# A change to a kernel

A Trainium2 kernel in raw Bass. Each change is traced through the code before it is run; then its result is given, and at the end why.

## The inputs

From the reference program:

~~~python
D_MODEL = 1024
BATCH = 1
SEQ = 256
DEPTH = 2
CHUNK = 64
Q_BLOCK = 128
MEM_LEN = 256
A_HEADS = 8
A_HEAD_DIM = 64
A_LEFT_CHUNKS = 8
A_BAND = (A_LEFT_CHUNKS + 1) * CHUNK
A_REL_MIN = -(CHUNK - 1)
A_REL_MAX = 256
A_REL_SIZE = A_REL_MAX - A_REL_MIN + 1
B_HEADS = 8
B_Q_LORA = 384
B_KV_LORA = 256
B_NOPE = 64
B_ROPE = 32
B_V = 64
ROPE_BASE = 10000.0
C_HEADS = 8
C_HEAD_DIM = 64
N_BRANCHES = 3
BRANCH_WIDTH = 512
A_COLS = 3 * A_HEADS * A_HEAD_DIM
B_COLS = B_Q_LORA + B_KV_LORA + B_ROPE
C_COLS = 3 * C_HEADS * C_HEAD_DIM
GATE_COLS = N_BRANCHES * D_MODEL
IN_COLS = A_COLS + B_COLS + C_COLS + C_HEADS + GATE_COLS
XA_HEADS = 4
XA_HEAD_DIM = 128
FFN_HIDDEN = ((8 * D_MODEL // 3 + 255) // 256) * 256
LN_EPS = 1e-5
RMS_EPS = 1e-6
CTX_LEN = 256
GRID_W = 64
A_WIDTH = 512
A_GROUPS = 4
CHUNK_2 = 128
B_QK_DIM = 64
B_V_DIM = 2 * B_QK_DIM
B_WIDTH = B_HEADS * B_V_DIM
QK_COLS = 2 * B_HEADS * B_QK_DIM
ROPE_THETA = 10000.0
C_WIDTH = 512
CONV_W = 3
N_BRANCH = 3
A_U = 0
def setup_inputs(seed=0):
    out = dict(first_inputs(seed))
    for name, value in second_inputs(seed + 1).items():
        if name != "x":
            out[name + "_2"] = value
    return out
def setup_inputs(seed=0):
    import zlib
    import numpy as np
    out = dict(_drawn_inputs(seed))
    spreads = {}
    factors = {'b_gate': 8.0,
     'b_q_norm': 8.0,
     'b_kv_norm': 8.0,
     'norm1_g_2': 4.497,
     'norm2_g_2': 18.791,
     'sgu_ln_g_2': 49.944,
     'sgu_b_2': 49.648,
     'q_norm_g_2': 29.551,
     'k_norm_g_2': 34.774,
     'lam_q1_2': 3.299,
     'lam_k1_2': 200.0,
     'lam_q2_2': 6.346,
     'lam_k2_2': 200.0,
     'subln_g_2': 200.0,
     'ffn_conv_b_2': 20.447}
    for name, (base, spread) in spreads.items():
        noise = np.random.default_rng([zlib.crc32(name.encode()), seed]).standard_normal(out[name].shape)
        drawn = base * np.exp(spread * noise) if base else spread * noise
        out[name] = __import__('jax').numpy.asarray(drawn.astype(out[name].dtype))
    for name, factor in factors.items():
        out[name] = (out[name] * factor).astype(out[name].dtype)
    return out
~~~

## The kernel

This version passes the check below. Parts that the changes do not touch are left out, as marked.

~~~python
from collections import Counter
from contextlib import ExitStack
import numpy as np
import concourse.bass as bass
from concourse import mybir
F32, F32R, I32, BF16 = mybir.dt.float32, mybir.dt.float32r, mybir.dt.int32, mybir.dt.bfloat16
ALU, ACT, AX = mybir.AluOpType, mybir.ActivationFunctionType, mybir.AxisListType
P, D, T, L = 128, 1024, 256, 2
KD = D // P
CH = 512
SLOTS, RAWS, UNIT = 4, 7, 1024
FFN = 2816
# ... lines 13 to 19 left out
QL, KVL, NH = 384, 256, 8
# ... lines 21 to 23 left out
P1 = dict(ln_mix_g=0, ln_mix_b=8, ln_xa_g=16, ln_xa_b=24, ln_ffn_g=32, ln_ffn_b=40, b_gate=48, q_norm=72, kv_norm=75, forget=77)
NP1 = 78
# ... lines 26 to 37 left out
XK, XV, XQ, LNSQ = 0, 4, 8, 16
LATB = 11
HALVES, QUARTERS, TILES = (0, 4), (0, 2, 4, 6), tuple(range(8))
# ... lines 41 to 52 left out
def ffn_units(chunk, unit, gu, down):
# ... lines 54 to 64 left out
    for j in (NCH - 2, NCH - 1):
        gate_up(j)
    for j in (NCH - 3, NCH - 2):
        down_pair(j)
# ... lines 69 to 75 stand in the diff
        for u in range(4):
            tile_units(w, c + u * P)
    def tile_units(w, c):
        plain.add(len(units))
        unit(w, [(k, c) for k in range(KD)], P)
    def between_heads(dense, w):
        left = iter(dense)
# ... lines 83 to 99 left out
        for half in range(2):
            unit(w, [(kn - 2, half * CH), (kn - 1, half * CH)], CH)
    paired = {n: v[n].reshape(L, D, 2, NCH, 256).swapaxes(2, 3).reshape(L, D, 2 * FFN) for n in ("ffn_w_gu", "ffn_up_2")}
    for l in range(L):
# ... lines 104 to 130 left out
        out(v["w_mix_out"][l], KD)
        first = len(units)
        for j in range(2):
            chunk(v["xa_w_kv"][l], j * CH)
        chunk(v["xa_w_q"][l], 0)
# ... lines 136 to 144 stand in the diff
        qk = w[:, QK_COL:V_COL].reshape(D, 2, 2, NH, 64).swapaxes(2, 3)[..., ROTATED].reshape(D, V_COL - QK_COL)
        return np.concatenate([w[:, :QK_COL], qk, w[:, V_COL:]], -1)
    def second(l):
        w_in = by_heads(v["w_in_2"][l])
# ... lines 149 to 163 left out
        out(v["w_out_2"][l], KD)
        ffn_units(chunk, unit, paired["ffn_up_2"][l], v["ffn_down_2"][l])
    second(0)
    for c in range(4, 8):
# ... lines 168 to 173 stand in the diff
        self.seen = Counter()
    def next(self, sem, n=1, view=""):
        self.seen[(sem.name, view)] += n
        return self.seen[(sem.name, view)]
    def ahead(self, sem, n=1, view=""):
        return self.seen[(sem.name, view)] + n
    def skip(self, sem, n=1, view=""):
# ... lines 181 to 184 left out
def advance(steps, n):
    for _ in range(n):
        next(steps)
def build(nc, a, split, n_first):
    n_units = len(split)
    order = np.cumsum([0] + split).tolist()
    with ExitStack() as ctx:
# ... lines 192 to 194 left out
        in_hi, in_lo = sb("in_hi", KD * T, F32R), sb("in_lo", KD * T, F32R)
# ... lines 196 to 201 left out
        probs = sb("probs", 4 * CH)
        ytok = sb("ytok", 4 * T)
        c1, c2 = sb("c1", NC1), sb("c2", NC2 + 4)
        rope_t = sb("rope_t", T)
        par1_all, par2_all = sb("par1_all", L * NP1), sb("par2_all", L * NP2)
# ... lines 207 to 213 left out
        share = sb("share", 1)
        lin = ctx.enter_context(nc.psum_tensor("lin", [P, 2, 2 * CH], F32))
        aux = ctx.enter_context(nc.psum_tensor("aux", [P, 4, CH], F32))
        def sem(name):
            return ctx.enter_context(nc.semaphore(name))
# ... lines 219 to 221 left out
        x_ready = sem("x_ready")
        x_hi = sem("x_hi")
        inputs_ready = sem("inputs_ready")
        resid_ready = sem("resid_ready")
        resid2 = sem("resid2")
        mean_ready = sem("mean_ready")
        centred = sem("centred")
# ... lines 229 to 234 stand in the diff
        inverse_wide = sem("inverse_wide")
        tiles_done = sem("tiles_done")
        ctx_sq = sem("ctx_sq")
        ctx_inverse = sem("ctx_inverse")
# ... lines 239 to 289 left out
        mod_used = sem("mod_used")
        mod_row = sem("mod_row")
# ... lines 292 to 317 left out
        def zt(i, n=1):
            return Z[:, i * T:(i + n) * T]
# ... lines 320 to 323 left out
        def half(h):
# ... lines 325 to 353 left out
        def mod_rows(g):
            return ytok[:, g % 4 * P:(g % 4 + 1) * P]
        def prob(g):
            c = g % 2 * CH
            return (probs[:, c:c + P], probs[:, c + P:c + SW])
        def probs_tr(e):
            return probs[:, (2 + e) * CH:(3 + e) * CH]
        def mod_out(g):
            return aux[:, 3, SW + 2 * (g % 2):SW + 2 * (g % 2) + 2]
        mean_out = aux[:, 0, 0:T]
        def square_sums(b):
            return aux[:, b, CH - 2:CH]
# ... lines 366 to 371 stand in the diff
            return slice(q * CH, (q + 1) * CH)
        def scaled(q):
            return aux[:, 2 + q % 2, :]
# ... lines 375 to 380 left out
        def _(sp):
            t = Count()
            sp.dma_start(x[:, half(0)], a["x_t"][:, half(0)]).then_inc(x_landed[0], 16)
# ... lines 384 to 386 left out
            for i in range(n_units):
                freed = i - RAWS
                if freed >= 0 and split[freed]:
                    sp.wait_ge(lo_pool, order[freed] + 1)
                elif freed >= 0:
                    sp.wait_ge(mod_used, freed - order[freed] + 1)
# ... lines 393 to 397 left out
            for q in range(4):
                sp.wait_ge(out_ready, t.next(out_ready, 2))
                sp.dma_start(a["out"][:, quarter(q)], x[:, quarter(q)]).then_inc(out_sent, 16)
            sp.wait_ge(out_sent, t.next(out_sent, 64))
        @block.gpsimd
        def _(pool):
            for i in range(n_units):
                if split[i]:
                    s = order[i] % SLOTS
                    pool.wait_ge(hi_ready, order[i] + 1)
                    pool.tensor_tensor(wlo[s][:, :], raw[i % RAWS][:, :], whi[s][:, :].bitcast(F32), ALU.subtract).then_inc(lo_pool, 1)
# ... lines 409 to 426 stand in the diff
                pe.matmul(out, wh, xh, start=start, stop=False, skip_group_check=True)
                pe.matmul(out, wh, xl, start=False, stop=False, skip_group_check=True)
                return pe.matmul(out, wl, xh, start=False, stop=stop, skip_group_check=True)
            def feature_units(p, kn=KD, kper=2, base=0, src=None, width=CH, tiles=((0, P), (P, P), (2 * P, P), (3 * P, P)), fresh=(),
                              after=()):
                xh, xl = src or (in_hi, in_lo)
                pe.wait_ge(lin_free[p], t.next(lin_free[p]))
                for k0 in range(0, kn, kper):
                    wh, wl = next_unit()
                    for k in range(k0, k0 + kper):
                        if k in fresh:
                            pe.wait_ge(inputs_ready, t.next(inputs_ready))
# ... lines 439 to 446 left out
            def feature_chunk(*args, **kw):
                run(feature_units(*args, **kw))
# ... lines 449 to 452 left out
            def token_units(p, src=None, after=(), fresh=()):
                xh, xl = src or (in_hi, in_lo)
                pe.wait_ge(lin_free[p], t.next(lin_free[p]))
                for k0 in range(0, KD, 2):
                    wh, wl = next_unit()
                    for k in range(k0, k0 + 2):
                        if k in fresh:
                            pe.wait_ge(inputs_ready, t.next(inputs_ready))
# ... lines 461 to 490 left out
            def mixer_out():
                for k in range(KD - 2):
                    if k in (0, KD // 2):
                        pe.wait_ge(inputs_ready, t.next(inputs_ready))
# ... lines 495 to 497 left out
            def mean_quarters(first, last):
                for q in range(first, last):
                    pe.wait_ge(resid_ready, t.next(resid_ready))
                    for k in (2 * q, 2 * q + 1):
                        mm = pe.matmul(mean_out, ones, x[:, k * T:(k + 1) * T], start=(k == 0), stop=(k == KD - 1))
                if last == 4:
                    mm.then_inc(mean_ready, 1)
            def token_sums(tiles, b, squared=sq_ready):
                for q in range(4):
                    pe.wait_ge(squared, t.next(squared))
                    for k in (2 * q, 2 * q + 1):
                        for tt in range(2):
                            mm = pe.matmul(square_sums(b)[:, tt:tt + 1], zt(tiles + k)[:, tt * P:(tt + 1) * P], ones[:, 0:1],
                                           start=(k == 0 and tt == 0), stop=(k == KD - 1), skip_group_check=True)
                mm.then_inc(var_ready, 1)
            def spread_inverse(b):
# ... lines 514 to 517 left out
                mm.then_inc(inverse_wide, 1)
            def ffn(after=(), context_norm=False, fresh=QUARTERS):
                def down(hp):
                    pe.wait_ge(hid_lo, t.next(hid_lo))
                    for k in range(2):
                        wh, wl = next_unit()
                        for j in range(KD):
                            mm = product(aux_tile(j), wh[:, j * P:(j + 1) * P],
                                         wl[:, j * P:(j + 1) * P], tile(br_hi, 2 * hp + k), tile(br_lo, 2 * hp + k),
                                         False, False)
                        mm.then_inc(units_used, 1)
                feature_chunk(0, fresh=fresh, after=after)
                if context_norm:
                    pe.wait_ge(ctx_inverse, t.next(ctx_inverse))
                for b in range(4):
                    pe.matmul(aux[:, b, :].rearrange("p (n t) -> p n t", n=8),
                              zero_w[:, 0:1].to_broadcast([P, P]), zero_w[:, :].unsqueeze(1).to_broadcast([P, 8, 64]), start=True, stop=False, skip_group_check=True)
                for i in range(NCH // 2 - 1):
                    feature_chunk(1)
                    down(2 * i % 3)
                    feature_chunk(0)
                    down((2 * i + 1) % 3)
                feature_chunk(1)
                feature_chunk(0)
                down((NCH - 3) % 3)
                down((NCH - 2) % 3)
# ... lines 544 to 561 stand in the diff
            def modulation_columns(p):
                pe.wait_ge(mod_row, t.next(mod_row))
                for j in range(4):
                    mm = pe.matmul(lin[:, p, CH + 2 * j:CH + 2 * j + 2], ytok[:, j * P:(j + 1) * P], c1[:, C1["pick"]:C1["pick"] + 2],
                                   start=True, stop=True)
                mm.then_inc(mod_trans, 1)
            def pair_scores(p):
                heads, rows = (2 * p, 2 * p + 1), 2 * p // NH
                if 2 * p % NH == 0:
                    pe.wait_ge((a_qk, b_qk, c_qk)[rows], t.next((a_qk, b_qk, c_qk)[rows]))
                for g in heads:
                    modulation_tile(aux[:, g % 2, SW:CH])
# ... lines 574 to 591 left out
            def transposes(g):
                first, second = prob(g)
# ... lines 594 to 597 left out
            def pair_transposes(p):
# ... lines 599 to 601 left out
                pe.wait_ge(mod_row, t.next(mod_row, 2))
# ... lines 603 to 606 left out
            def pair_values(p):
# ... lines 608 to 615 left out
                for e in range(2):
                    pe.matmul(aux[64 * e:64 * e + 64, 2, P:T], v[:, CH + (h + e) * 64:CH + (h + e + 1) * 64], probs_tr(e)[:, T:T + P],
                              start=False, stop=True, skip_group_check=True).then_inc(pv_done, 1)
            def latent_means():
                pe.wait_ge(sq_ready, t.next(sq_ready))
# ... lines 621 to 710 left out
            def memory_fill():
                middle = None
                for i in range(len(ADA_XA)):
                    p = (i + 1) % 2
                    yield from modulation_units(p, middle)
# ... lines 716 to 722 stand in the diff
                if l == 0:
                    pe.wait_ge(const_landed, t.next(const_landed, 16))
                    pe.wait_ge(silu_ready, t.next(silu_ready))
                fill = first_fill()
# ... lines 727 to 739 left out
                for d in range(2):
                    feature_chunk(1 - d, 4, base=8, src=(br_hi, br_lo))
                mixer_out()
                pe.wait_ge(inputs_ready, t.next(inputs_ready))
                keys = feature_units(0, src=(br_hi, br_lo))
                mean_quarters(0, 2)
                advance(keys, 1)
                mean_quarters(2, 4)
                advance(keys, 2)
                token_sums(LNSQ, 1)
# ... lines 750 to 756 stand in the diff
                advance(fill, 1)
                for h in range(4):
                    if h < 3:
                        memory_scores(h + 1)
# ... lines 761 to 773 left out
                for h in range(2):
                    last_blocks(out, 2, h, (br_hi, br_lo))
                norm_with_modulation()
                after = {1: norm_columns}
# ... lines 778 to 796 stand in the diff
                    for j in range(4):
                        mm = pe.matmul(lin[:, 1, i * CH + 2 * j:i * CH + 2 * j + 2], ytok[:, i * CH + j * P:i * CH + (j + 1) * P],
                                       c1[:, C1["pick"]:C1["pick"] + 2], start=True, stop=True)
                mm.then_inc(mod_trans, 1)
            def keep_busy(count):
                for _ in range(count):
                    pe.matmul(lin[:, 0, 0:CH].rearrange("p (n t) -> p n t", n=8), zero_w[:, 0:1].to_broadcast([P, P]),
                              zero_w[:, :].unsqueeze(1).to_broadcast([P, 8, 64]), start=True, stop=True, skip_group_check=True)
            def rms():
                for tiles in PARTS[:-1]:
                    pe.wait_ge(sq_ready, t.next(sq_ready))
                    for k in tiles:
                        rows = slice(32 * (k % 4), 32 * (k % 4) + 32)
                        mm = pe.matmul(shares[rows, :], ones[:, 0:32], zt(MG + k), start=(k < 4), stop=(k >= 3), skip_group_check=True)
                mm.then_inc(shares_done, 1)
                pe.wait_ge(sq_ready, t.next(sq_ready))
# ... lines 813 to 815 left out
                pe.wait_ge(shares_ready, t.next(shares_ready))
# ... lines 817 to 819 left out
                mm.then_inc(var_ready, 1)
# ... lines 821 to 914 left out
            pe.sem_inc(units_used, SLOTS)
# ... lines 916 to 933 left out
        def _(act):
            t = Count()
            n = [0]
            def hi_part():
                i = n[0]
                n[0] += 1
                if i < n_units and split[i]:
# ... lines 941 to 943 left out
                    act.activation(whi[s % SLOTS][:, :], raw[i % RAWS][:, :], ACT.Copy).then_inc(hi_ready, 1)
            def hi_parts(count):
                for _ in range(count):
                    hi_part()
            def units_done(more=0):
                act.wait_ge(units_used, order[n[0] + more - SLOTS] + SLOTS)
# ... lines 950 to 953 left out
            def evacuate(p, count, dst, src=None, func=ACT.Copy, scale=1.0):
                hi_parts(count)
                units_done()
                act.activation(dst, lin[:, p, :] if src is None else src, func, scale=scale).then_inc(lin_free[p], 1)
            def input_hi(dst, src):
                act.wait_ge(x_ready, t.next(x_ready))
                act.activation(dst, src, ACT.Copy).then_inc(x_hi, 1)
            def root(dst, src, done, scale, e):
                act.activation(dst, src, ACT.Sqrt, bias=eps[0:dst.shape[0], e:e + 1], scale=scale).then_inc(done, 1)
# ... lines 963 to 965 left out
            def quarter_hi(q, src):
                input_hi(in_hi[:, quarter(q)], src)
            def squares(first, last):
                for q in range(first, last):
                    act.wait_ge(centred, t.next(centred))
                    act.activation(zt(LNSQ + 2 * q, 2), x[:, quarter(q)], ACT.Square).then_inc(sq_ready, 1)
            def norm_root(b, e):
                act.wait_ge(var_ready, t.next(var_ready))
                root(token_std, square_sums(b), std_ready, 1.0, e)
            def latent_square(q):
                act.activation(zt(MG + 2 * q, 2), x[:, quarter(q)], ACT.Square).then_inc(sq_ready, 1)
# ... lines 977 to 981 left out
            def transposed(n, e=0):
                act.wait_ge(trans_done, t.next(trans_done))
                act.activation(probs_tr(e)[:, 0:n], aux[:, 2 + e, 0:n], ACT.Copy).then_inc(pt_ready, 1)
            def output_hi(tile, count, b=3):
                act.wait_ge(pv_done, t.next(pv_done, count))
                act.activation(br_hi[:, tile * T:(tile + 1) * T], aux[:, b, 0:T], ACT.Copy).then_inc(y_hi, 1)
            def modulation_units(p, o=0):
                yield from units(3)
                hi_part()
                act.wait_ge(mod_used, n[0] - SLOTS - order[n[0] - SLOTS])
                act.activation(ytok[:, o:o + CH], lin[:, p, o:o + CH], ACT.Copy).then_inc(mod_row, 1)
                yield
# ... lines 994 to 1003 left out
            def first_fill():
# ... lines 1005 to 1016 left out
                act.activation(zt(LSQ, 5), zt(LAT, 5), ACT.Square).then_inc(sq_ready, 1)
# ... lines 1018 to 1034 left out
                act.activation(e, e, ACT.Ln, bias=eps[0:NH, 2:3]).then_inc(f_log, 1)
# ... lines 1036 to 1038 left out
                act.activation(zt(BQ, 4)[0:64], lin[0:64, 0, :], ACT.Copy, scale=96 ** -0.5).then_inc(lin_free[0], 1)
# ... lines 1040 to 1042 left out
                act.activation(zt(BQ + 4, 4)[0:64], lin[0:64, 1, :], ACT.Copy, scale=96 ** -0.5).then_inc(lin_free[1], 1)
# ... lines 1044 to 1053 left out
                act.activation(out[0:64, 1:8:2], keys[64:128], ACT.Copy).then_inc(lin_free[1], 1)
# ... lines 1055 to 1070 left out
            def modulation_column(l, g):
                m = l * 96 + 2 * g
                act.activation(mods_all[:, m:m + 2], mod_out(g), ACT.Identity,
                               bias=par2_all[:, l * NP2 + P2["ada_b"] + g:l * NP2 + P2["ada_b"] + g + 1]).then_inc(mod_added, 1)
            def first_layer(l):
# ... lines 1076 to 1101 left out
                hi_parts(4)
                input_hi(in_hi[:, half(0)], zt(MERGED, 8)[:, half(0)])
                hi_parts(2)
                input_hi(in_hi[:, half(1)], zt(MERGED, 8)[:, half(1)])
                act.wait_ge(mem_landed, t.next(mem_landed, 16))
                act.activation(br_hi[:, 0:8 * T], zt(MEM, 8), ACT.Copy).then_inc(x_hi, 1)
                hi_parts(8)
                hi_parts(1)
                squares(0, 4)
# ... lines 1111 to 1118 stand in the diff
                memory_heads()
                last = l == L - 1
                if last:
                    act.wait_ge(ctx_landed, t.next(ctx_landed, 16))
                for q in range(4):
# ... lines 1124 to 1135 stand in the diff
            def memory_exps(h):
                act.wait_ge(maxed, t.next(maxed))
                for tt in range(2):
                    s = aux[:, h % 2, tt * T:(tt + 1) * T]
                    act.activation(s, s, ACT.Exp, bias=stat(h, "minus")[:, tt:tt + 1], accum_out=stat(h, "total")[:, tt:tt + 1])
                act.drain().then_inc(exp_done, 1)
            def memory_heads():
# ... lines 1143 to 1146 left out
                for h in range(4):
                    if h < 3:
                        memory_exps(h + 1)
                    advance(fill, XA_BEFORE_T[h])
# ... lines 1151 to 1171 stand in the diff
                    hi_parts(units)
                    if conv:
                        act.wait_ge(conv_out, t.next(conv_out))
                        src = zt(GB + 4 * p, 2)
                    else:
                        units_done()
                        src = lin[:, p, 0:CH]
                    base = GB if conv else 0
                    act.activation(zt(base + 8 + 2 * p, 2), src, ACT.Silu).then_inc(glu_ready, 1)
                    act.wait_ge(hid_f32, t.next(hid_f32))
                    act.activation(br_hi[:, b * CH:(b + 1) * CH], zt(base + 12 + 2 * p, 2), ACT.Copy).then_inc(hid_hi, 1)
                hidden(0, 4)
                for i in range(NCH // 2 - 1):
                    hidden(2 * i + 1, 4)
                    hidden(2 * i + 2, 6)
                    hi_parts(2)
                hidden(NCH - 2, 4)
                hidden(NCH - 1, 4)
                if conv:
                    act.preload_act_table(ACT.Sqrt)
                for q in range(4):
                    if context_norm:
                        quarter_hi(q, ctx_scaled[:, quarter(q)])
                    hi_part()
            def modulated_hi(l, shift, k):
                act.wait_ge(x_ready, t.next(x_ready))
                act.activation(in_hi[:, k * T:(k + 1) * T], scaled_tile(k), ACT.Identity, bias=mod[l][:, shift + k:shift + k + 1]).then_inc(x_hi, 1)
            def rms(l, x, shift, then=None):
                for tiles in PARTS:
                    act.wait_ge(resid2, t.next(resid2, len(tiles)))
                    s = slice(tiles[0] * T, (tiles[-1] + 1) * T)
                    act.activation(zt(MG + tiles[0], len(tiles)), x[:, s], ACT.Square).then_inc(sq_ready, 1)
# ... lines 1204 to 1210 left out
            def qk_chunk(p, roots, last=None, end=None):
# ... lines 1212 to 1217 left out
                act.activation(probs[:, 0:2 * CH], lin[:, p, :], ACT.Square).then_inc(qk_sq, 1)
# ... lines 1219 to 1256 left out
            def second_layer(l, x, kts, rotate, normed=None):
                act.dma_start(zt(S2, 2), a["sgu_w"][l * P:(l + 1) * P, :]).then_inc(sgu_landed, 16)
                act.dma_start(zt(S2 + 2, 2), a["sgu_b"][l:l + 1, :].to_broadcast([P, CH])).then_inc(sgu_landed, 16)
                act.dma_start(zt(S2 + 4, 2), a["lam"][l:l + 1, :].to_broadcast([P, CH])).then_inc(sgu_landed, 16)
# ... lines 1261 to 1321 left out
            act.dma_start(ytok[:, 0:T].bitcast(I32), a["positions"].to_broadcast([P, T])).then_inc(pos_landed, 16)
# ... lines 1323 to 1330 left out
            act.activation(silc_wide[:, :].rearrange("p (k s) -> p k s", s=32)[:, :, 0:2],
                           silc[:, :].rearrange("p (k s) -> p k s", s=2), ACT.Copy).then_inc(silu_ready, 1)
# ... lines 1333 to 1368 left out
        def _(dve):
# ... lines 1370 to 1372 left out
            def copy(dst, src):
                return dve.tensor_scalar(dst, src, 1.0, None, ALU.mult)
# ... lines 1375 to 1382 left out
            def lo_parts(count):
                run(units(count))
            def units_done():
                dve.wait_ge(units_used, order[n[0] - SLOTS] + SLOTS)
# ... lines 1387 to 1389 left out
            def par1(name, l, k=0, count=1):
                c = l * NP1 + P1[name] + k
                return par1_all[:, c:c + count]
# ... lines 1393 to 1395 left out
            def input_lo(dst, src, hi):
                dve.wait_ge(x_hi, t.next(x_hi))
                tt_(dst, src, hi.bitcast(F32), ALU.subtract).then_inc(inputs_ready, 1)
            def half_lo(h, src):
                input_lo(in_lo[:, half(h)], src[:, half(h)], in_hi[:, half(h)])
            def split_halves(src, scale=None, shift=None):
                for h in range(2):
# ... lines 1403 to 1409 left out
                    settle().then_inc(x_ready, 1)
# ... lines 1411 to 1416 left out
            def residual(src, free=None):
                for h in range(2):
                    for q in quarters_done(2 * h):
# ... lines 1420 to 1422 left out
                        settle().then_inc(resid_ready, 1)
            def centre():
                dve.wait_ge(mean_ready, t.next(mean_ready))
                for q in range(4):
                    tt_(three(x[:, quarter(q)], 2), three(x[:, quarter(q)], 2), over(mean_out, 2), ALU.subtract).then_inc(centred, 1)
# ... lines 1428 to 1432 left out
            def scale_shift(name, l, split=True):
                dve.wait_ge(inverse_wide, t.next(inverse_wide))
                for q in range(4):
                    tt_(three(scaled(q), 2), three(x[:, quarter(q)], 2), over(inverse_out(1), 2), ALU.mult)
                    settle()
                    if q and split:
                        quarter_lo(q - 1, x[:, quarter(q - 1)])
                    for k in (2 * q, 2 * q + 1):
                        dve.tensor_scalar(x[:, k * T:(k + 1) * T], scaled(q)[:, k % 2 * T:(k % 2 + 1) * T], par1(name + "_g", l, k),
                                          par1(name + "_b", l, k), ALU.mult, ALU.add)
                    if split:
                        settle().then_inc(x_ready, 1)
# ... lines 1445 to 1450 stand in the diff
                tt_(mods_all[:, rows:rows + 8].rearrange("p (t s) -> p t s", s=2),
                    lin[:, p, CH:CH + 8].rearrange("p (t s) -> p t s", s=2),
                    par2("ada_b", l, 4 * c, 4).unsqueeze(2).to_broadcast([P, 4, 2]), ALU.add).then_inc(lin_free[p], 1)
# ... lines 1454 to 1457 left out
            def lowest(g):
# ... lines 1459 to 1465 left out
                copy(mod_rows(g), aux[:, g % 2, SW:CH]).then_inc(mod_row, 1)
# ... lines 1467 to 1474 left out
            def output_lo(tile, b=3):
                dve.wait_ge(y_hi, t.next(y_hi))
                s = slice(tile * T, (tile + 1) * T)
                tt_(br_lo[:, s], aux[:, b, 0:T], br_hi[:, s].bitcast(F32), ALU.subtract).then_inc(y_lo_done, 1)
            def latent_norm(l):
# ... lines 1480 to 1488 left out
                settle().then_inc(x_ready, 1)
            def latent_lo():
                dve.wait_ge(x_hi, t.next(x_hi))
                s = slice(LATB * T, (LATB + 5) * T)
                tt_(br_lo[:, s], zt(LAT, 5), br_hi[:, s].bitcast(F32), ALU.subtract).then_inc(lat_lo, 1)
# ... lines 1494 to 1508 left out
            def forget_sum():
                dve.wait_ge(f_log, t.next(f_log))
                settle()
                dve.tensor_tensor_scan(zt(TMP + 3)[0:NH], zt(TMP + 1)[0:NH], zt(TMP + 2)[0:NH], 0.0, ALU.add, ALU.subtract).then_inc(f_sum, 1)
# ... lines 1513 to 1517 left out
            def forget_queries():
                dve.wait_ge(f_query, t.next(f_query))
                copy(small[:, 112:128], lin[:, 0, 0:16]).then_inc(lin_free[0], 1)
# ... lines 1521 to 1582 left out
            def first_layer(l):
                copy(gb[:, :], par1("b_gate", l, 0, 24)).then_inc(gate_bias, 1)
# ... lines 1585 to 1611 left out
                for d in range(2):
# ... lines 1613 to 1616 left out
                    tt_(out, out, two[:, half(d)], ALU.add)
                    settle().then_inc(x_ready, 1)
                    half_lo(d, merged)
                input_lo(br_lo[:, 0:8 * T], zt(MEM, 8), br_hi[:, 0:8 * T])
                lo_parts(6)
                residual(lambda q: aux[:, q, :])
                lo_parts(1)
                centre()
# ... lines 1625 to 1631 stand in the diff
                lo_parts(2)
                residual(lambda q: lin[:, q // 2, q % 2 * CH:(q % 2 + 1) * CH], lin_free)
                norm_with_modulation(l, "ln_xa", ADA_LN_XA)
                last = l == L - 1
                if last:
# ... lines 1637 to 1639 left out
                    dve.wait_ge(inverse_wide, t.next(inverse_wide))
                    copy(ctx_scale, inverse_out(0)).then_inc(ctx_inverse, 1)
                    settle()
                ffn(l, False, last)
# ... lines 1644 to 1654 stand in the diff
                    last = tt_(mods_all[:, rows:rows + 8].rearrange("p (t s) -> p t s", s=2),
                               lin[:, 1, i * CH:i * CH + 8].rearrange("p (t s) -> p t s", s=2),
                               par2("ada_b", l, 4 * c, 4).unsqueeze(2).to_broadcast([P, 4, 2]), ALU.add)
                last.then_inc(lin_free[1], 1)
            def memory_fill(l):
                middle = None
                for i, c in enumerate(ADA_XA):
                    yield from units(1)
                    lo_part()
                    if middle:
                        middle()
                    yield
                    yield from units(2)
                    middle = lambda c=c, p=(i + 1) % 2: modulation_bias(l, c, p)
# ... lines 1669 to 1697 left out
            def context_quarter(q):
# ... lines 1699 to 1703 left out
                settle().then_inc(x_ready, 1)
            def ffn(l, conv, context_norm=False):
                def hidden(j, count):
                    p, b = j % 2, j % 3
                    if conv:
# ... lines 1709 to 1719 left out
                        for c in range(4):
                            last = dve.scalar_tensor_tensor(o[c][:, 0:T - 1], u[c][:, 1:T], w[c][:, 2:3], o[c][:, 0:T - 1],
                                                            ALU.mult, ALU.add)
                        last.then_inc(lin_free[p], 1)
# ... lines 1724 to 1737 left out
                    tt_(br_lo[:, b * CH:(b + 1) * CH], h, br_hi[:, b * CH:(b + 1) * CH].bitcast(F32),
                        ALU.subtract).then_inc(hid_lo, 1)
# ... lines 1740 to 1752 left out
            def layer_params(l, stream):
                dve.wait_ge(mod_added, L * HEADS)
# ... lines 1755 to 1764 left out
            def rms_modulate(l, x, i, shift):
                inverse_std()
                dve.wait_ge(inverse_wide, t.next(inverse_wide))
                for k in range(KD + 1):
                    if k < KD:
                        if k > 2:
                            settle()
                        dve.scalar_tensor_tensor(scaled_tile(k), x[:, k * T:(k + 1) * T], mscale[l][:, 8 * i + k:8 * i + k + 1], inverse_out(0),
                                                 ALU.mult, ALU.mult).then_inc(x_ready, 1)
                    if k:
                        o = slice((k - 1) * T, k * T)
                        dve.wait_ge(x_hi, t.next(x_hi))
                        dve.scalar_tensor_tensor(in_lo[:, o], scaled_tile(k - 1), mod[l][:, shift + k - 1:shift + k], in_hi[:, o].bitcast(F32),
                                                 ALU.add, ALU.subtract).then_inc(inputs_ready, 1)
                settle()
            def copy_shares():
                dve.wait_ge(shares_done, t.next(shares_done))
                copy(share_copy, shares).then_inc(shares_ready, 1)
            def gated_residual(l, x, gate, done=resid2):
                for h in range(2):
                    for q in quarters_done(2 * h):
                        for k in (2 * q, 2 * q + 1):
                            xs = x[:, k * T:(k + 1) * T]
                            dve.scalar_tensor_tensor(xs, aux[:, k // 2, (k % 2) * T:(k % 2 + 1) * T], mod[l][:, gate + k:gate + k + 1], xs,
                                                     ALU.mult, ALU.add).then_inc(done, 1)
# ... lines 1790 to 1804 left out
            def qk_chunk(c, rotate, then=None):
# ... lines 1806 to 1809 left out
                dve.tensor_reduce(qk_squares, probs[:, 0:2 * CH].rearrange("p (n d) -> p n d", d=64), AX.X, ALU.add).then_inc(qk_ss, 1)
# ... lines 1811 to 1848 left out
            def second_fill(l):
# ... lines 1850 to 1864 left out
                settle().then_inc(x_ready, 1)
                yield
                for i in range(4):
# ... lines 1868 to 1870 left out
                    if i == 0:
                        dve.wait_ge(x_hi, t.next(x_hi))
                        s = slice(12 * T, 16 * T)
                        tt_(br_lo[:, s], lin[:, 0, :], br_hi[:, s].bitcast(F32), ALU.subtract).then_inc(lin_free[0], 1)
# ... lines 1875 to 1884 left out
                    else:
                        tt_(lin[:, 0, :], lin[:, 0, :], gate, ALU.mult)
                        settle()
                        tt_(out, lin[:, 0, :], out, ALU.add).then_inc(lin_free[0], 1)
                    settle()
                    yield
            def diff_heads(l, kts):
# ... lines 1892 to 1896 left out
                def combine(n):
# ... lines 1898 to 1905 left out
                    dve.scalar_tensor_tensor(p, aux[:, 1, 0:kts * P], ratio[:, 1:2], p, ALU.mult, ALU.add).then_inc(probs_ready, 1)
# ... lines 1907 to 1929 left out
            def second_layer(l, x, kts, rotate, coming=None, done=resid2):
# ... lines 1931 to 1951 left out
                for tt in range(2):
                    vt = zt(GB + 4 + 2 * tt, 2)
                    last = dve.tensor_scalar(vt, vt, small[:, 40 + 2 * tt:41 + 2 * tt], small[:, 14 + tt:15 + tt],
# ... lines 1955 to 2034 left out
            rows = slice(64, 128)
# ... lines 2036 to 2045 left out
            dve.tensor_scalar(turns, ang, 1 / pi2, column["quarter"], ALU.mult, ALU.add)
# ... lines 2047 to 2083 left out
def shape_constants():
# ... lines 2085 to 2088 left out
    half = 16
# ... lines 2090 to 2115 left out
def kernel(**inputs):
# ... lines 2117 to 2125 left out
    par1 = np.concatenate(one + [gate, tiles(v["b_q_norm"]), tiles(v["b_kv_norm"]), forget], -1)
# ... lines 2127 to 2133 left out
    weights, n_first, split = stream(v)
    data = dict(
        x_t=feature_major(v["x"]), ctx_t=feature_major(v["ctx_2"]), mem_t=feature_major(v["mem"]),
        positions=v["positions"], const1=c1, const2=c2, wstream=weights,
        par1=par1.transpose(1, 0, 2).reshape(P, L * NP1), par2=par2.transpose(1, 0, 2).reshape(P, L * NP2),
# ... lines 2139 to 2145 left out
    args = {n: nc.dram_tensor(f"in_{n}", w.shape, mybir.dt.from_np(w.dtype), kind="ExternalInput").ap()
            for n, w in data.items()}
    args["out"] = nc.dram_tensor("out_x", (P, KD * T), F32, kind="ExternalOutput").ap()
    args["kv_store"] = nc.dram_tensor("kv_store", (P, 16 * T), F32, kind="Internal").ap()
# ... lines 2150 to 2153 left out
~~~

## The check

Each version is built for the chip and then run in the instruction-level simulator with its race detector on. The run must end, and the outputs must be finite and agree with the reference within bounds. A version can fail by a data race, a semaphore race, a deadlock, NaN or inf, wrong values, a read of memory that it has not written, or a refusal by the build. The simulator fills memory that was never written with NaN and refuses most reads of bytes that still belong to an earlier tile.

## Change 1, to the kernel above

~~~diff
--- before.py
+++ after.py
@@ -69,7 +69,7 @@
     for half in range(2):
         unit(down, [(2 * NCH - 2, half * CH), (2 * NCH - 1, half * CH)], CH)
 def stream(v):
-    units, plain = [], set()
+    units, plain, norms = [], set(), []
     def unit(w, blocks, width):
         units.append(np.concatenate([w[k * P:(k + 1) * P, c:c + width] for k, c in blocks], -1))
     def modulation(w, c):
@@ -136,9 +136,11 @@
         for c in ADA_XA:
             modulation(ada, c * CH)
         out(v["xa_w_o"][l], 4)
+        norms.append(len(units))
         for c in ADA_LN_XA:
             modulation(ada, c * CH)
         ffn_units(chunk, unit, paired["ffn_w_gu"][l], v["ffn_w_down"][l])
+        norms.append(len(units))
         for c in ADA_LN_FFN:
             modulation(ada, c * CH)
     def by_heads(w):
@@ -168,6 +170,10 @@
         chunk(by_heads(v["w_in_2"][1]), c * CH)
     for l in range(L):
         second(l)
+    for i in norms:
+        units[i:i + 12] = units[i + 8:i + 12] + units[i:i + 8]
+        plain -= set(range(i, i + 8))
+        plain |= set(range(i + 4, i + 12))
     return np.concatenate(units, 0), first, [i not in plain for i in range(len(units))]
 class Count:
     def __init__(self):
@@ -229,6 +235,8 @@
         sq_ready = sem("sq_ready")
         shares_done = sem("shares_done")
         shares_ready = sem("shares_ready")
+        means_done = sem("means_done")
+        means_ready = sem("means_ready")
         var_ready = sem("var_ready")
         std_ready = sem("std_ready")
         inverse_ready = sem("inverse_ready")
@@ -366,6 +374,9 @@
         def inverse_out(b):
             return aux[:, b, 0:T]
         shares, share_copy = aux[:, 0, T:2 * T], probs[:, 0:T]
+        mean_shares, mean_copy, square_shares = aux[:, 1, 0:T], probs[:, T:2 * T], aux[:, 2, 0:T]
+        def normed_tile(k):
+            return aux[:, 2 + k % 2, 0:T]
         token_std, token_inverse = small[:, 48:50], small[:, 50:52]
         ctx_scale, ctx_scaled = q_st[:, 0:T], zt(MERGED, 8)
         def quarter(q):
@@ -409,18 +420,21 @@
         @block.tensor
         def _(pe):
             t = Count()
-            n = [0]
+            n, chunk_end = [0], [None]
             ident, ones = c1[:, 0:128], c1[:, 128:256]
             def tile(buf, i, n=1):
                 return buf[:, i * T:(i + n) * T]
             def next_unit():
                 s = order[n[0]]
                 n[0] += 1
+                if n[0] == chunk_end[0]:
+                    n[0] += 8
                 pe.wait_ge(lo_pool, s + 1)
                 return whi[s % SLOTS], wlo[s % SLOTS]
-            def next_raw():
-                i = n[0]
-                n[0] += 1
+            def next_raw(at=None):
+                i = n[0] if at is None else next(at)
+                if at is None:
+                    n[0] += 1
                 pe.wait_ge(landed[i % RAWS], 16 * (i // RAWS + 1))
                 return raw[i % RAWS]
             def product(out, wh, wl, xh, xl, start, stop):
@@ -544,18 +558,18 @@
                 pe.wait_ge(hid_lo, t.next(hid_lo))
                 for h in range(2):
                     last_blocks(aux_tile, (NCH - 1) % 3 * 2, h, (br_hi, br_lo))
-            def modulation_tile(out):
-                w = next_raw()
+            def modulation_tile(out, at=None):
+                w = next_raw(at)
                 for k in range(KD):
                     j = 32 * (k % 4)
                     mm = pe.matmul(out[j:j + 32], silc_wide[:, 32 * k:32 * k + 32], w[:, k * P:(k + 1) * P],
                                    start=(k < 4), stop=(k >= 4), skip_group_check=True)
                 mm.then_inc(mod_used, 1)
-            def modulation_units(p, middle=None, o=0):
+            def modulation_units(p, middle=None, o=0, at=None):
                 if o == 0:
                     pe.wait_ge(lin_free[p], t.next(lin_free[p]))
                 for u in range(4):
-                    modulation_tile(lin[:, p, o + u * P:o + (u + 1) * P])
+                    modulation_tile(lin[:, p, o + u * P:o + (u + 1) * P], at)
                     if middle and u == 1:
                         middle()
                     yield
@@ -716,7 +730,7 @@
                     middle = lambda p=p: modulation_columns(p)
             def first_layer(l):
                 if l:
-                    feature_chunk(0, fresh=QUARTERS, after={1: norm_columns})
+                    feature_chunk(0, fresh=TILES, after={1: norm_columns})
                 else:
                     feature_chunk(0, fresh=HALVES)
                 feature_chunk(1)
@@ -750,7 +764,7 @@
                 advance(keys, 1)
                 spread_inverse(1)
                 token_chunk(1, (br_hi, br_lo))
-                feature_chunk(0, fresh=QUARTERS)
+                feature_chunk(0, fresh=TILES)
                 fill = memory_fill()
                 advance(fill, 1)
                 memory_scores(0)
@@ -778,19 +792,45 @@
                 if l == L - 1:
                     token_sums(MG, 0, ctx_sq)
                     after[2] = lambda: spread_inverse(0)
-                ffn(after, l == L - 1)
+                ffn(after, l == L - 1, TILES)
                 norm_with_modulation()
+            def group_sum(out, src, k):
+                return pe.matmul(out[32 * (k % 4):32 * (k % 4) + 32, :], ones[:, 0:32], src, start=(k < 4), stop=(k >= 2), skip_group_check=True)
             def norm_with_modulation():
-                first, second = modulation_units(1), modulation_units(1, o=CH)
-                mean_quarters(0, 2)
-                advance(first, 2)
-                mean_quarters(2, 4)
-                advance(first, 2)
-                advance(second, 1)
-                token_sums(LNSQ, 1)
-                advance(second, 1)
+                at = iter(range(n[0] + 4, n[0] + 12))
+                chunk_end[0] = n[0] + 4
+                first, second = modulation_units(1, at=at), modulation_units(1, o=CH, at=at)
+                pe.wait_ge(resid_ready, t.next(resid_ready))
+                for q in range(3):
+                    if q < 2:
+                        pe.wait_ge(resid_ready, t.next(resid_ready))
+                    for k in (2 * q, 2 * q + 1):
+                        mm = group_sum(mean_shares, x[:, k * T:(k + 1) * T], k)
+                mm.then_inc(means_done, 1)
+                pe.wait_ge(resid_ready, t.next(resid_ready))
+                for k in (6, 7):
+                    pe.matmul(mean_out, ones, x[:, k * T:(k + 1) * T], start=(k == 6), stop=False, skip_group_check=True)
+                pe.wait_ge(means_ready, t.next(means_ready))
+                pe.matmul(mean_out, share[:, :].to_broadcast([P, P]), mean_copy, start=False, stop=True, skip_group_check=True).then_inc(mean_ready, 1)
+                advance(first, 3)
+                for q in range(3):
+                    pe.wait_ge(sq_ready, t.next(sq_ready))
+                    for k in (2 * q, 2 * q + 1):
+                        mm = group_sum(square_shares, zt(LNSQ + k), k)
+                mm.then_inc(shares_done, 1)
+                pe.wait_ge(sq_ready, t.next(sq_ready))
+                for k in (6, 7):
+                    for tt in range(2):
+                        pe.matmul(square_sums(1)[:, tt:tt + 1], zt(LNSQ + k)[:, tt * P:(tt + 1) * P], ones[:, 0:1],
+                                  start=(k == 6 and tt == 0), stop=False, skip_group_check=True)
+                pe.wait_ge(shares_ready, t.next(shares_ready))
+                for tt in range(2):
+                    mm = pe.matmul(square_sums(1)[:, tt:tt + 1], share_copy[:, tt * P:(tt + 1) * P], share[:, :],
+                                   start=False, stop=True, skip_group_check=True)
+                mm.then_inc(var_ready, 1)
+                advance(first, 1)
                 spread_inverse(1)
-                advance(second, 2)
+                advance(second, 4)
             def norm_columns():
                 pe.wait_ge(mod_row, t.next(mod_row, 2))
                 for i in range(2):
@@ -1111,8 +1151,8 @@
                 hi_parts(2)
                 norm_root(1, 0)
                 evacuate(0, 1, zt(XK, 4))
-                for q in range(4):
-                    quarter_hi(q, x[:, quarter(q)])
+                for k in range(KD):
+                    normed_hi("ln_mix_b", l, k)
                 evacuate(1, 4, zt(XV, 4))
                 evacuate(0, 4, zt(XQ, 4), scale=128 ** -0.5)
                 act.drain().then_inc(staged, 1)
@@ -1124,12 +1164,12 @@
                     if last:
                         act.activation(zt(MG + 2 * q, 2), context[:, quarter(q)], ACT.Square).then_inc(ctx_sq, 1)
                     hi_part()
-                norm_with_modulation()
+                norm_with_modulation("ln_xa_b", l)
                 if last:
                     norm_root(0, 1)
                 ffn(False, last)
                 hi_parts(2)
-                norm_with_modulation(not last)
+                norm_with_modulation("ln_ffn_b", l, not last)
             def memory_fill():
                 for i in range(len(ADA_XA)):
                     yield from modulation_units((i + 1) % 2)
@@ -1151,21 +1191,28 @@
                     transposed(CH)
                     advance(fill, XA_BEFORE_V[h])
                     output_hi(h, 1)
-            def norm_with_modulation(split=True):
+            def normed_hi(name, l, k):
+                shift = par1_all[:, l * NP1 + P1[name] + k:l * NP1 + P1[name] + k + 1]
+                act.wait_ge(x_ready, t.next(x_ready))
+                act.activation(in_hi[:, k * T:(k + 1) * T], normed_tile(k), ACT.Identity, bias=shift)
+                act.activation(x[:, k * T:(k + 1) * T], normed_tile(k), ACT.Identity, bias=shift).then_inc(x_hi, 1)
+            def norm_with_modulation(name, l, split=True):
                 act.preload_act_table(ACT.Sqrt)
-                first, second = modulation_units(1), modulation_units(1, CH)
-                advance(first, 3)
-                squares(0, 2)
-                advance(first, 1)
-                squares(2, 4)
-                advance(second, 1)
+                i = n[0] - SLOTS
+                used = i - order[i]
+                def rows(half):
+                    act.wait_ge(mod_used, used + 4 + 4 * half)
+                    act.activation(ytok[:, half * CH:(half + 1) * CH], lin[:, 1, half * CH:(half + 1) * CH], ACT.Copy).then_inc(mod_row, 1)
+                hi_parts(8)
+                squares(0, 4)
                 norm_root(1, 0)
-                for q in range(3):
-                    advance(second, 1)
-                    if split:
-                        quarter_hi(q, x[:, quarter(q)])
-                if split:
-                    quarter_hi(3, x[:, quarter(3)])
+                rows(0)
+                for k in range(KD if split else 0):
+                    normed_hi(name, l, k)
+                    if k == 2:
+                        rows(1)
+                if not split:
+                    rows(1)
             def ffn(conv, context_norm=False):
                 def hidden(j, units):
                     p, b = j % 2, j % 3
@@ -1445,6 +1492,20 @@
                 if split:
                     quarter_lo(3, x[:, quarter(3)])
                 settle()
+            def normed_tiles(name, l):
+                dve.wait_ge(inverse_wide, t.next(inverse_wide))
+                for k in range(KD + 1):
+                    if k < KD:
+                        if k > 1:
+                            settle()
+                        dve.scalar_tensor_tensor(normed_tile(k), x[:, k * T:(k + 1) * T], par1(name + "_g", l, k), inverse_out(1),
+                                                 ALU.mult, ALU.mult).then_inc(x_ready, 1)
+                    if k:
+                        o = slice((k - 1) * T, k * T)
+                        dve.wait_ge(x_hi, t.next(x_hi))
+                        dve.scalar_tensor_tensor(in_lo[:, o], normed_tile(k - 1), par1(name + "_b", l, k - 1), in_hi[:, o].bitcast(F32),
+                                                 ALU.add, ALU.subtract).then_inc(inputs_ready, 1)
+                settle()
             def modulation_bias(l, c, p):
                 dve.wait_ge(mod_trans, t.next(mod_trans))
                 rows = l * 96 + c * 8
@@ -1625,7 +1686,7 @@
                 lo_parts(2)
                 inverse_std()
                 lo_parts(1)
-                scale_shift("ln_mix", l)
+                normed_tiles("ln_mix", l)
                 lo_parts(4)
                 lo_parts(4)
                 memory_heads(l)
@@ -1644,11 +1705,17 @@
                 residual(lambda q: aux[:, q, :])
                 norm_with_modulation(l, "ln_ffn", ADA_LN_FFN, not last)
             def norm_with_modulation(l, name, chunks, split=True):
-                lo_parts(4)
+                lo_parts(8)
+                dve.wait_ge(means_done, t.next(means_done))
+                copy(mean_copy, mean_shares).then_inc(means_ready, 1)
                 centre()
+                dve.wait_ge(shares_done, t.next(shares_done))
+                copy(share_copy, square_shares).then_inc(shares_ready, 1)
                 inverse_std()
-                lo_parts(4)
-                scale_shift(name, l, split)
+                if split:
+                    normed_tiles(name, l)
+                else:
+                    scale_shift(name, l, False)
                 dve.wait_ge(mod_trans, t.next(mod_trans))
                 for i, c in enumerate(chunks):
                     rows = l * 96 + c * 8
~~~

### Trace

1. The hunks in order.
- `stream`: `norms` records each index `i` just before the 8 plain units of a norm. Units `i..i+11` become 4 chunk units followed by 8 plain ones, and `plain` shifts to `i+4..i+11`.
- Semaphores `means_done` and `means_ready` are added.
- Views: `mean_shares` (aux bank 1), `square_shares` (bank 2), `normed_tile` (banks 2 and 3), `mean_copy` (`probs[:, T:2T]`).
- PE: `chunk_end` in `next_unit`, and an `at` iterator for raw units. Fresh waits become `TILES`. `norm_with_modulation` is rewritten.
- ACT: `normed_hi` appears, and `norm_with_modulation` is rewritten around `rows`.
- DVE: `normed_tiles` appears, and `norm_with_modulation` gains two copies.

2. Unit indices. With `n[0] = i` on PE, `at` yields `i+4..i+11` and `chunk_end` is `i+4`. The next four `next_unit` calls take `i..i+3`; the fourth makes `n[0] = i+4` and adds 8, giving `i+12`. `first` draws four raw units and `second` four, so `at` is exactly used up. For layer 0's `ffn_w_gu`, `chunk` supplies four units of two k blocks each, as its users consume. Whether the streams after the FFN norms also open with four split units lies in left-out lines.

3. Can the raw ring deadlock, since PE takes `i+4` before `i`? Ring depth is 7. Unit `i+7` waits for `lo_pool >= order[i]+1`, which needs only the ACT and GpSimd splits of `i`, not PE's use of it. Unit `i+11` waits for `mod_used` of `i+4`, whose index `freed - order[freed] + 1` counts plain units in increasing order, the order PE uses them. No cycle.

4. Who splits `i..i+3`? ACT runs four ahead: `units_done` uses `n[0] - SLOTS`. On entry ACT has `n[0] = i+4`, so the preceding `hi_part` calls, formerly on plain units, now split the chunk.
- Before `ln_xa` the four-trip `q` loop does it. Unit `i` needs the slot of the first `xa_w_o` unit, which PE frees after `memory_heads`, already behind ACT.
- At the FFN tail, after `hidden(NCH - 1, 4)`, two down units and then `i..i+3` remain: 4 calls plus `hi_parts(2)`. Unit `i+2` needs the first last-down unit consumed, which needs `hid_lo`, and ACT's part of that is done.
- `hi_parts(8)` then meets only plain units.

5. `rows`: `i = n[0] - SLOTS` is taken before `hi_parts(8)`, so `used = i - order[i]` counts plain units before `i`. The waits are `used+4` and `used+8`. PE finishes `first` before `spread_inverse(1)` and `second` before the FFN chunk. `rows(1)` follows `normed_hi` of tile 2 and needs no chunk matmul. `norm_columns` waits for two `mod_row`, both reachable. The two halves of `lin[:, 1]` are different banks, so ACT reading half 0 does not meet PE writing half 1.

6. Means. PE waits once, again at q=0, again at q=1, and a fourth time before tiles 6 and 7: four `resid_ready`. The first write to bank 1 comes after two, so DVE has finished quarter 1, which in the FFN residual reads `aux[:, 1, :]`. Bank 0 is written after four.
- `group_sum`: k=0..3 start quadrants 0..3; k=4 and 5 add to quadrants 0 and 1. The Trainium skill's PSUM page says a first matmul clears bits per bank and quadrant, so the start at k=1 leaves quadrant 0's bits alone.
- `mean_out`: k=6 starts, k=7 adds, the share product adds. `share` spreads 32 equal rows, as `rms` does, but its value is set in a left-out line.

7. `mean_copy` and `share_copy` lie in `probs[:, 0:512]`. Earlier readers are the score transposes, ordered to DVE through `trans_done`, `pt_ready`, `pv_done` and `y_hi`. Reuse in the next norm follows `mean_ready` and `std_ready` from PE's reads. DVE signals `means_ready` after the copy, and PE waits for it before reading.

8. Squares. PE waits for three `sq_ready` and then a fourth, and `squares(0, 4)` gives four. `square_shares` is in bank 2 while DVE's `centre` reads bank 0. `square_sums(1)` starts in bank 1 after the copy of `mean_shares` (`means_ready`). Its start at tile 6, column 0 clears the bank's bits, so column 1 overwrites first and adds later. DVE copies bank 2 while PE works in bank 1. `norm_root` waits for `var_ready`, counted once on each path.

9. `normed_tiles` and ACT.
- k=0 writes bank 2.
- k=1 writes bank 3, waits for `x_hi` of tile 0, and reads tile 0. Its own write is ordered through `x_ready`, ACT and `x_hi`.
- k=2 does `settle()` and writes bank 2, after ACT (by `x_hi`) and DVE have finished tile 0.
- At k=8 only tile 7 is read.

ACT reads tile k while DVE reads or writes tiles k-1 or k+1, in the other bank, or bank 1. Each `scalar_tensor_tensor` has one PSUM tensor input, within the PSUM page's limit, and the writes to PSUM are fp32.

10. Does `x_hi` on the second activation cover the first, which writes `in_hi`? The skill calls ScalarE's queue strict FIFO and says attached updates fire on completion; it does not separately state that ScalarE writes land in order. A checker that demands an increment per write would object here. The two streams are similar `Identity` activations with no accumulator, so one overtaking the other has no support in the code. The suspicion stays small but not closed.

11. ACT now writes `x[:, k]`. DVE's read of that tile came before `x_ready`; DVE's next touch of `x`, in `residual`, follows its eight `x_hi` waits. PE's reads of `x` ended before `mean_ready`. The bias comes from `par1_all`, which DVE used before signalling `x_ready`.

12. Counts of `inputs_ready`: eight per `normed_tiles`, matched by `fresh=TILES` in the three callers (`ln_mix`, `ln_xa`, and `ln_ffn` of layer 0 into layer 1). For `ln_ffn` of the last layer `split` is false, so there ACT makes no `normed_hi`, DVE uses `scale_shift(..., False)`, and no increments appear.

13. FFN zeroing of banks 0..3 follows `feature_chunk(0, fresh=TILES)`, whose last wait implies tile 7 was read by ACT and DVE. With the context norm, `spread_inverse(0)` sits at `after[2]`, behind `norm_columns`, so DVE's `mod_trans` wait is met before its second `inverse_std`.

14. No fault follows from printed lines. The riskiest new access is DVE's write of `normed_tile(k)` over the bank of tile k-2, closed by `dve.wait_ge(x_hi, t.next(x_hi))` and `settle()`. What remains is the single increment of step 10 and the left-out start of the second stream. The forecast is that it passes.

Verdict before the run: it passes the check (chance of passing: 75 in 100).

### Result

The version passed the check.

## Why change 1 passed

A near version failed with a data race:

~~~text
PsumBankConflict: PSUM bank conflict (core 0): DVE READ(aux) and the earlier Activation READ(aux) both use PSUM bank 6, partitions 0-31, and nothing orders them: the earlier instruction is Activation instruction #258 and engine DVE is only synchronized with Activation instructions through #257.
Prior Instruction I-26005 : ACT Activation out=[dt.float32@x_set:[[2048, 128], [1, 256]]] in=[dt.float32@aux_set+1024:[[2048, 128], [1, 256]], dt.float32@par1_all_set+8:[[156, 128], [1, 1]], 1, 0] func=ActivationFunctionType.Identity  update:S[x_kept]++1
[cut]
~~~

From that version to this one:

~~~diff
--- before.py
+++ after.py
@@ -238,5 +238,4 @@
         means_done = sem("means_done")
         means_ready = sem("means_ready")
-        x_kept = sem("x_kept")
         var_ready = sem("var_ready")
         std_ready = sem("std_ready")
@@ -1196,6 +1195,6 @@
                 shift = par1_all[:, l * NP1 + P1[name] + k:l * NP1 + P1[name] + k + 1]
                 act.wait_ge(x_ready, t.next(x_ready))
-                act.activation(in_hi[:, k * T:(k + 1) * T], normed_tile(k), ACT.Identity, bias=shift).then_inc(x_hi, 1)
-                act.activation(x[:, k * T:(k + 1) * T], normed_tile(k), ACT.Identity, bias=shift).then_inc(x_kept, 1)
+                act.activation(in_hi[:, k * T:(k + 1) * T], normed_tile(k), ACT.Identity, bias=shift)
+                act.activation(x[:, k * T:(k + 1) * T], normed_tile(k), ACT.Identity, bias=shift).then_inc(x_hi, 1)
             def norm_with_modulation(name, l, split=True):
                 act.preload_act_table(ACT.Sqrt)
@@ -1499,5 +1498,4 @@
                     if k < KD:
                         if k > 1:
-                            dve.wait_ge(x_kept, t.next(x_kept))
                             settle()
                         dve.scalar_tensor_tensor(normed_tile(k), x[:, k * T:(k + 1) * T], par1(name + "_g", l, k), inverse_out(1),
@@ -1508,5 +1506,4 @@
                         dve.scalar_tensor_tensor(in_lo[:, o], normed_tile(k - 1), par1(name + "_b", l, k - 1), in_hi[:, o].bitcast(F32),
                                                  ALU.add, ALU.subtract).then_inc(inputs_ready, 1)
-                dve.wait_ge(x_kept, t.next(x_kept, 2))
                 settle()
             def modulation_bias(l, c, p):
~~~

The place most easily broken is the two ACT reads of each `normed_tile(k)`: one activation writes `in_hi`, the next rewrites `x`. DVE then reads the same tile's bank for `in_lo`, and two tiles later overwrites it. In the passing version the only increment sits on the second activation, `.then_inc(x_hi, 1)`. DVE's `dve.wait_ge(x_hi, t.next(x_hi))` therefore orders its read of the bank after both ACT reads.

The near version put `x_hi` on the first activation and `x_kept` on the second. DVE read the tile after `x_hi` alone. The message shows this: the earlier instruction is the `Identity` activation with `update:S[x_kept]++1`, instruction #258, while DVE is synchronized only through #257, which by the diff is likely the `in_hi` activation. Both are reads, and both use PSUM bank 6 (`aux` offset 1024 elements in, so `aux` bank 2, an even tile).

The deciding rule is on the PSUM skill page, and the message applies it: two engines on one bank and quadrant at once collide, reads against reads included. The later overwrite two tiles on was guarded by `x_kept` in the near version; now the previous trip's `x_hi` wait covers it.

The trace in hindsight. Step 9 decided it: ACT and DVE meet on a tile only through `x_ready` and `x_hi`. It gave the alternation of banks rather than naming the placement of `x_hi` after both activations; step 10 came to that line from the other side.



Step 10's doubt, whether `x_hi` on the second activation covers the first, is settled for the checker by the pass; for the chip the skill gives strict FIFO and update on completion, and no run here shows it. Steps 2 and 6 rested on left-out lines (the start of the following stream, the value of `share`); the pass settles both for the simulator.

To carry over. When one ACT tile in PSUM gets a second reader, check that the semaphore another engine waits on before touching that bank is raised by the last ACT access, by an ACT compute instruction or drain after it, or by an instruction that another engine issues after waiting for one of these, since reads against reads in one bank and quadrant collide too.
